# A change to a kernel

A Trainium2 kernel in raw Bass. Each change is traced through the code before it is run; then its result is given, and at the end why.

## The inputs

From the reference program:

~~~python
D_MODEL = 1024
BATCH = 1
SEQ = 256
DEPTH = 1
CHUNK = 64
Q_BLOCK = 128
TOKEN_BLOCK = 128
EPS = 1e-6
SB_HEADS = 8
SB_HEAD_DIM = 64
SB_WIDTH = SB_HEADS * SB_HEAD_DIM
MLA_HEADS = 8
MLA_NOPE_DIM = 64
MLA_ROPE_DIM = 32
MLA_QK_DIM = MLA_NOPE_DIM + MLA_ROPE_DIM
MLA_V_DIM = 64
MLA_Q_RANK = 384
MLA_KV_RANK = 256
MLA_WIDTH = MLA_HEADS * MLA_V_DIM
ROPE_THETA = 10000.0
MIX_WIDTH = SB_WIDTH + MLA_WIDTH
IN_SPLITS = (SB_WIDTH, 2 * SB_WIDTH, 3 * SB_WIDTH,
             3 * SB_WIDTH + MLA_Q_RANK,
             3 * SB_WIDTH + MLA_Q_RANK + MLA_KV_RANK)
IN_PROJ_WIDTH = 3 * SB_WIDTH + MLA_Q_RANK + MLA_KV_RANK + MLA_ROPE_DIM
PEER_HEADS = 8
PEER_N_KEYS = 128
PEER_N_EXPERTS = PEER_N_KEYS * PEER_N_KEYS
PEER_KEY_DIM = 256
PEER_HALF_DIM = PEER_KEY_DIM // 2
PEER_TOPK = 16
DEPTH_2 = 2
GRID_W = 64
CTX_LEN = 256
FOURIER_WIDTH = D_MODEL // 4
FOURIER_GROUPS = 4
FOURIER_GROUP_DIM = FOURIER_WIDTH // FOURIER_GROUPS
DIFF_WIDTH = D_MODEL - FOURIER_WIDTH
def setup_inputs(seed=0):
    out = dict(first_inputs(seed))
    for name, value in second_inputs(seed + 1).items():
        if name != "x":
            out[name + "_2"] = value
    return out
def setup_inputs(seed=0):
    import zlib
    import numpy as np
    out = dict(_drawn_inputs(seed))
    spreads = {}
    factors = {'cq_norm': 5.559,
     'ckv_norm': 3.715,
     'q_norm': 4.879,
     'k_norm': 4.94,
     'sb_out_norm': 4.996,
     'mla_out_norm': 5.003,
     'ffn_norm': 8.0,
     'peer_w_q': 4.932,
     'peer_sub_keys': 4.917,
     'peer_u': 5.431,
     'peer_v': 4.919,
     'mix_norm_g_2': 2.792,
     'ev_lambda_q2_2': 8.0,
     'ev_lambda_k2_2': 8.0,
     'ev_subln_g_2': 25.98,
     'od_pw1_b_2': 43.292,
     'od_dw_b_2': 34.499,
     'od_ln_g_2': 91.336,
     'od_ln_b_2': 200.0,
     'od_pw2_b_2': 156.907,
     'ada_b_2': 3.474,
     'ffn_norm_g_2': 8.0,
     'ev_lambda_q1_2': 6.025,
     'ev_lambda_k1_2': 3.77}
    for name, (base, spread) in spreads.items():
        noise = np.random.default_rng([zlib.crc32(name.encode()), seed]).standard_normal(out[name].shape)
        drawn = base * np.exp(spread * noise) if base else spread * noise
        out[name] = __import__('jax').numpy.asarray(drawn.astype(out[name].dtype))
    for name, factor in factors.items():
        out[name] = (out[name] * factor).astype(out[name].dtype)
    return out
~~~

## The kernel

This version passes the check below. Parts that the changes do not touch are left out, as marked.

~~~python
from contextlib import ExitStack
import numpy as np
import concourse.bass as bass
from concourse import mybir
ALU = mybir.AluOpType
ACT = mybir.ActivationFunctionType
F32 = mybir.dt.float32
F32R = mybir.dt.float32r
I32 = mybir.dt.int32
U32 = mybir.dt.uint32
AX = mybir.AxisListType
P = 128
T = 256
TB = T // P
D = 1024
KC = D // P
EPS = 1e-6
H1 = 8
SBD = 64
# ... lines 20 to 24 left out
H2, VD = 6, 128
S2 = 2 * T
# ... lines 27 to 30 left out
PE_CONV = (3, 4, 5, 6, 7)
# ... lines 32 to 37 left out
NB = 4
LAMBDA_INIT = 0.2
FF_PEEL, FF_UNROLL, FF_LOOPS = 3, 4, 4
GB = 4
ROUND = 12582912.0
SB_ADA = 32
def ada_after(i, part):
    n = 4 * i + 2 * part
    return [("ada", n), ("ada", n + 1)] if n < SB_ADA else []
IN_ORDER = (6, 7, 8, 0, 1, 2, 3, 4, 5)
def plan_tiles():
# ... lines 49 to 57 left out
    t += [("eo", c) for c in range(8)]
    for layer in range(2):
        if layer:
            t += [("pw1", c) for c in range(16)] + [("pw2", c) for c in range(8)]
        for f in range(NF):
            t += [("a", layer, f), ("b", layer, f)]
            if f:
                t.append(("d", layer, f - 1))
        t.append(("d", layer, NF - 1))
    return t
def attention_rounds():
    for i in range(H1 + 4):
# ... lines 70 to 82 stand in the diff
        order += [("rep", c)] + ([("pw1", c + 3)] if c + 3 < KC else [])
        if c > PE_CONV[0]:
            order.append(("conv", c - 1))
    return order + [("rep", PE_CONV[-1]), ("conv", PE_CONV[-2]), ("mean", 0), ("conv", PE_CONV[-1])]
def plan_groups():
    uq, ukv = ([(what, tb, hf) for hf in range(2) for tb in range(TB)] for what in ("uq", "ukv"))
    g = [("lam",), ("norm", 0), ("in", 6), ("in", 7), ("in", 8), ("norm", 1), ("in", 0), ("norm", 2)]
    g += uq + [("in", 1)] + ukv + [("in", 2), ("in", 3), ("in", 4), ("in", 5)]
    for i, new, one, two_, three, four in attention_rounds():
        if three is not None:
            g.append(("pT", three))
        if new is not None:
            g.append(("z", new))
        if one is not None:
            g.append(("t", one))
        if new is not None:
            g.append(("qkT", new))
        if one is not None:
            g.append(("s", one))
        if i == H1 + 3:
            g.append(("norm", 3))
    g += [("norm", 4)] + [("wo", c) for c in range(4)]
    g += [("norm", 5)] + [("pq", c) for c in range(8)]
    g += [("ss", tb, q) for tb in range(TB) for q in range(4)]
    g += [("u", c) for c in range(UT // 2)]
    g += [("rt", 0), ("rt", 1)]
    g += [("u", c) for c in range(UT // 2, UT)]
    g += [("g", c) for c in range(T // GB)]
    g += [("vt", q) for q in range(4)]
    g += [("norm", 6)] + [("q", c) for c in range(3)] + [("f", 0), ("norm", 7)]
    g += [("fy", 0), ("fy", 1), ("fz", 0), ("fw", 0)]
# ... lines 114 to 125 stand in the diff
    g += [(what, c) for what, c in conv_order() if what != "rep"]
    g += [("norm", 10)] + [("pw2", c) for c in range(4)]
    g.append(("norm", 11))
    g += [(x, 1, f) for f in range(NF) for x in ("fa", "fb")]
    g.append(("norm", 12))
    return g
TILES = plan_tiles()
GROUPS = plan_groups()
TILE_NO = {name: n for n, name in enumerate(TILES)}
GROUP_NO = {name: n for n, name in enumerate(GROUPS)}
# ... lines 136 to 163 left out
PARAMS = [("attn_norm", 8), ("cq_norm", 3), ("ckv_norm", 2), ("sb_out_norm", 4), ("mla_out_norm", 4),
          ("ffn_norm", 8), ("ada_b", 96), ("mix_norm_g", 16), ("ffn_norm_g", 16), ("subln", 1),
          ("pw1_b", 16), ("dw_w", PE_CONV[0] * CONV), ("dw_p", len(PE_CONV) * TAPG * 4), ("dw_b", 8), ("ln_g", 8), ("ln_b", 8), ("pw2_b", 8),
          ("final_g", 8), ("cc", 16), ("lambdas", 4), ("q_norm", 96), ("k_norm", 96), ("fw", 128)]
CONSTS = [("ident", 128), ("ones", 128), ("iota", 128), ("ntri", 128), ("nones", 128),
# ... lines 169 to 176 left out
def build(nc, d):
    with ExitStack() as ctx:
        def sb(name, shape, dt=F32):
            return ctx.enter_context(nc.sbuf_tensor(name, shape, dt))
        def sem(name):
            return ctx.enter_context(nc.semaphore(name))
# ... lines 183 to 205 left out
        small = sb("small", [P, 64])
# ... lines 207 to 210 left out
        acc = [ctx.enter_context(nc.psum_tensor(f"acc{i}", [P, 512], F32)) for i in range(4)]
# ... lines 212 to 215 left out
        ident, ones, iota = con("ident"), con("ones"), con("iota")
# ... lines 217 to 234 left out
        kpe = a1["kpe"].rearrange("p (b n) -> p b n", b=TB)
# ... lines 236 to 241 left out
        qt = a1["qt"].rearrange("p (b h e) -> p b h e", b=TB, h=H1)
        kt = a1["kt"].rearrange("p (b h e) -> p b h e", b=TB, h=H1)
        vt = a1["vt"].rearrange("p (b h e) -> p b h e", b=TB, h=H1)
# ... lines 245 to 251 left out
        sc = a2["sc"].rearrange("p (b m n) -> p b m n", b=TB, n=NKEY)
        cand = a2["cand"].rearrange("p (h n) -> p h n", h=PH)
        oh = a2["oh"].rearrange("p (n a) -> p n a", a=TOPK)
        a2r = cut([("s", 256), ("iu", 256), ("i", 256), ("b", 128), ("bu", 128), ("ab", 256), ("au", 256),
                   ("out", TB * 384)], base=J * T // 2 + 12288)
# ... lines 257 to 261 left out
        r_out = a2r["out"].rearrange("p (b q n) -> p b q n", b=TB, q=3)
# ... lines 263 to 266 left out
        a3_spec = ([("cst2", c2n), ("ctx", 2048), ("hc", 2048), ("kall", H2 * S2), ("vall", 4 * H2 * VD),
                  ("qf", H2 * T), ("rot", H2 * T), ("fT", 2 * T), ("Y", TB * 512), ("ZT", 2 * T),
                  ("E0", 2 * S2), ("E1", 2 * S2), ("aT", 4 * T), ("oT", H2 * T), ("osq", H2 * T),
                  ("orn", H2 * T), ("mix2", 2048), ("fs", 2 * T), ("fg", 2 * T)])
        a3, a3_at = cut(a3_spec), offsets(a3_spec)[0]
        hch, hcl = (nc.alloc_sbuf_tensor_at(name, [P, KC, T], F32R, offset=arena_at + 4 * a3_at[place][0])
                    for name, place in (("hch", "ctx"), ("hcl", "osq")))
        c2 = {k: a3["cst2"][:, a:b] for k, (a, b) in c2o.items()}
        ctxT = a3["ctx"].rearrange("p (c t) -> p c t", t=T)
        hc = a3["hc"].rearrange("p (c t) -> p c t", t=T)
        kall = a3["kall"].rearrange("p (h s) -> p h s", h=H2)
        vall = a3["vall"].rearrange("p (s n) -> p s n", s=4)
        qf = a3["qf"].rearrange("p (h t) -> p h t", h=H2)
        rot = a3["rot"].rearrange("p (h t) -> p h t", h=H2)
# ... lines 281 to 288 stand in the diff
        fg = a3["fg"].rearrange("p (b t) -> p b t", b=2)
        a4 = cut([("up", KC * UPW), ("cv", 2048), ("cv2", 2048), ("xc", 2048), ("sig", 512),
                  ("diag", len(PE_CONV) * TAPG * P), ("rep", 2 * 4 * REPW)], base=c2n + 4096)
        upad = a4["up"].rearrange("p (c n) -> p c n", c=KC)
        cv = a4["cv"].rearrange("p (c t) -> p c t", t=T)
        cv2 = a4["cv2"].rearrange("p (c t) -> p c t", t=T)
        xc = a4["xc"].rearrange("p (c t) -> p c t", t=T)
# ... lines 296 to 337 left out
        ada_used = sem("ada_used")
        rows_copied = sem("rows_copied")
        columns_made = sem("columns_made")
        ada_ready = sem("ada_ready")
        x_added = sem("x_added")
        v_by_act, v_by_dve = sem("v_by_act"), sem("v_by_dve")
        rotated = sem("rotated")
# ... lines 345 to 352 stand in the diff
        silued = sem("silued")
        final = sem("final")
        o_done, o_moved = sem("o_done"), sem("o_moved")
        mo_done, mo_moved = sem("mo_done"), sem("mo_moved")
        latent_weights = sem("latent_weights")
        gates = sem("gates")
        padded = sem("padded")
        diagonals = sem("diagonals")
# ... lines 361 to 366 left out
        def split_high(n, it=None, per=0):
# ... lines 368 to 372 left out
            nc.scalar.activation(wh[:, q % 2, :], ring[:, s, :], ACT.Copy).then_inc(high_ready, 1)
# ... lines 374 to 388 left out
        def full(eng, name):
            b = GROUP_NO[name] % NB
            if name in LAST_TILE:
                used(eng, LAST_TILE[name])
            else:
                eng.wait_ge(bank_full[b], bank_fills(name))
            return psr[b]
        def drains(ins, name):
            return ins.then_inc(bank_drained[GROUP_NO[name] % NB], 1)
        def drained(eng, name):
            b, u = use(GROUP_NO[name], NB)
            eng.wait_ge(bank_drained[b], u + 1)
# ... lines 401 to 408 left out
            def do(self, ins):
                ins.then_inc(self.s, 1)
                self.n += 1
                self.eng.wait_ge(self.s, self.n)
# ... lines 413 to 479 left out
        def _(pe):
            mm = nc.tensor.matmul
            g_at = [0]
            def bank(name):
                assert GROUPS[g_at[0]] == name, (GROUPS[g_at[0]], name)
                b, u = use(g_at[0], NB)
                g_at[0] += 1
                if u:
                    pe.wait_ge(bank_drained[b], u)
                return psr[b]
            def fills(ins, name):
                ins.then_inc(bank_full[GROUP_NO[name] % NB], 1)
# ... lines 492 to 576 left out
            def columns(pair):
                pe.wait_ge(rows_copied, pair + 1)
                for m in range(2):
                    n = 4 * pair + 2 * m
                    last = mm(acc[0][:, n:n + 2], rows[:, pair % 2, m * P:(m + 1) * P], con("sel"), start=True, stop=True,
                              skip_group_check=True)
# ... lines 583 to 628 left out
            def log_sums(hd):
                ps = bank(("t", hd))
                pe.wait_ge(fails, hd + 1)
# ... lines 632 to 639 left out
            for i, new, one, two_, three, four in attention_rounds():
# ... lines 641 to 676 left out
                if four is not None:
# ... lines 678 to 680 left out
                    outputs(acc[3], lambda tb: vt[:, tb, four, :], two["PT"][:, four % 2, :], four).then_inc(mo_done, 1)
# ... lines 682 to 733 left out
            def expert_out(it=None, first=False):
                for j in range(KC):
# ... lines 736 to 739 left out
                    def products(act_part, weights, start=False, stop=False):
                        for tb in range(TB):
                            for half in range(2):
                                last = mm(acc[2 * tb + half][:, :], act_part[:, j, tb * P:(tb + 1) * P],
                                          weights[:, w, half * 512:(half + 1) * 512], start=start, stop=stop,
                                          skip_group_check=True)
# ... lines 746 to 770 left out
            for tb in range(TB):
                ps = bank(("fy", tb))
                for n, m in enumerate(("dc", "ds")):
                    for c in range(2):
                        last = mm(ps[:, (2 * n + c) * P:(2 * n + c + 1) * P], fT[:, c, tb * P:(tb + 1) * P], c2[m],
                                  start=True, stop=True)
                fills(last, ("fy", tb))
            ps = bank(("fz", 0))
            drained(pe, ("fy", 0))
            drained(pe, ("fy", 1))
            for c in range(2):
                for n, m in enumerate(("ct", "nst")):
                    for tb in range(TB):
                        last = mm(ps[:, c * T:(c + 1) * T], Y[:, tb, (2 * n + c) * P:(2 * n + c + 1) * P],
                                  c2[m][:, tb * T:(tb + 1) * T], start=(n + tb == 0), stop=(n + tb == 2))
            fills(last, ("fz", 0))
            ps = bank(("fw", 0))
            drained(pe, ("fz", 0))
            fw = par("fw").rearrange("p (c n) -> p c n", c=2)
            for g in range(4):
                r, c = 64 * (g % 2), g // 2
                last = mm(ps[r:r + 64, c * T:(c + 1) * T], fw[r:r + 64, c, :], ZT[r:r + 64, c, :],
                          start=True, stop=True)
            fills(last, ("fw", 0))
# ... lines 795 to 797 left out
            banks = [(what, parts, bank((what, "B"))) for what, parts in (("v2", h_parts), ("vc", hc_parts))]
            split_tokens([TILE_NO["ev", m] for m in range(2)], 256,
                         [(ps[:, tb * T:(tb + 1) * T], what, parts, tb) for what, parts, ps in banks for tb in range(TB)])
            split_tokens([TILE_NO["ev", 2 + m] for m in range(4)], 512,
                         [(acc[2 * s + tb][:, :], (s, tb), parts, tb) for s, parts in enumerate((hc_parts, h_parts))
                          for tb in range(TB)])
            pe.wait_ge(rotated, 2)
            for what, i in diff_order():
                hd, tb = i // 2, i % 2
                if what == "s2":
                    for c in range(2):
                        ps = bank(("s2", i, c))
# ... lines 810 to 835 stand in the diff
                ps = bank(("eo", c))
                fills(features(ps, "eo", c, mix2), ("eo", c))
            def ffn(layer):
                per = 3 * FF_UNROLL
                def up(what, f, it, turn=None):
                    n = TILE_NO[what, layer, f]
                    b, ub = use(GROUP_NO["f" + what, layer, f], NB)
                    pe.wait_ge(bank_drained[b], at(it, 2 * FF_UNROLL, lambda g: g // NB, GROUP_NO["f" + what, layer, f]))
                    split_product(n, [(psr[b][:, 0:T], chunk(k), *h_parts(k)) for k in range(KC)], (0,), it=it, per=per, turn=turn)
                def down(f, it):
                    q = NF * layer + f
                    pe.wait_ge(fg_low, q + 1 if it is None else it * FF_UNROLL + (q + 1))
                    split_product(TILE_NO["d", layer, f],
                                  [(acc[c // 2][:, (c % 2) * T:(c % 2 + 1) * T], chunk(c), fgh[:, f % 2, :], fgl[:, f % 2, :])
# ... lines 850 to 862 left out
            def replicas(c):
                n = PE_CONV.index(c)
                drained(pe, ("pw1", c))
                for b in range(4):
                    if n:
                        pe.wait_ge(rep_moved, 4 * (n - 1) + b + 1)
                    for r in range(4):
                        last = mm(acc[b][32 * r:32 * r + 32, 0:REPW], ident[:, 32 * b:32 * b + 32],
                                  upad[:, c, r:r + REPW], start=True, stop=True, skip_group_check=True)
                    last.then_inc(rep_made, 1)
            def packed_conv(c):
                n = PE_CONV.index(c)
                ps = bank(("conv", c))
                pe.wait_ge(rep_moved, 4 * (n + 1))
                for k in range(TAPG):
                    for b in range(4):
                        last = mm(ps[32 * b:32 * b + 32, 0:T], diag[:, n, k, 32 * b:32 * b + 32],
                                  rep[:, n % 2, b, 4 * k:4 * k + T], start=(k == 0), stop=(k == TAPG - 1),
                                  skip_group_check=True)
                fills(last, ("conv", c))
# ... lines 883 to 909 left out
        def _(act):
            st = Steps(act, act_step)
            A = nc.scalar.activation
            def norm(k, src, n, waits, prev=None, piece_ready=None):
# ... lines 914 to 920 left out
                for q in range((n + 1) // 2):
# ... lines 922 to 924 left out
                    A(sq[:, c0 * T:c1 * T], src[:, c0:c1, :], ACT.Square).then_inc(squares, 1)
            def added(n, step=1):
                return lambda q: act.wait_ge(x_added, n + step * (q + 1))
            def rootof(k):
                drained(act, ("norm", k))
                A(rms[:, :], ms[:, :], ACT.Sqrt).then_inc(root, 1)
# ... lines 931 to 939 left out
            drains(A(small[:, 2:4], ps[:, 0:2], ACT.Exp), ("lam",))
            def h_highs(k, turn):
                for q in range(4):
# ... lines 943 to 946 left out
                    A(hh[:, 2 * q:2 * q + 2, :], h[:, 2 * q:2 * q + 2, :], ACT.Copy).then_inc(h_high, 1)
# ... lines 948 to 955 left out
            def latent_ready(what):
                for hf in range(2):
                    for tb in range(TB):
# ... lines 959 to 961 left out
                        else:
                            kv = ps[:, :].rearrange("p (h e) -> p h e", h=4)
                            A(kt[:, tb, 4 * hf:4 * hf + 4, 0:NOPE], kv[:, :, 0:NOPE], ACT.Copy).then_inc(act_step, 1)
                            st.n += 1
                            ins = A(vt[:, tb, 4 * hf:4 * hf + 4, :], kv[:, :, NOPE:2 * NOPE], ACT.Copy)
                        drains(ins, (what, tb, hf))
            def head_roots(n):
                act.wait_ge(head_ms, n + 1)
                A(small[:, 24 + 16 * n:40 + 16 * n], small[:, 8:24], ACT.Sqrt).then_inc(head_root, 1)
            def copy_rows(tiles):
                if tiles:
# ... lines 973 to 977 left out
                    A(rows[:, pair % 2, :], a[:, 0:2 * P], ACT.Copy).then_inc(rows_copied, 1)
            h_highs(0, 0)
            for c in IN_ORDER:
# ... lines 981 to 992 left out
                elif c == 7:
                    A(cq[:, 2, :], ps[:, 0:T], ACT.Copy).then_inc(act_step, 1)
                    st.n += 1
                    ins = A(ckv[:, 0, :], ps[:, T:2 * T], ACT.Copy)
                else:
                    A(ckv[:, 1, :], ps[:, 0:T], ACT.Copy).then_inc(act_step, 1)
                    st.n += 1
                    ins = A(kpe[:, :, :], ps[:, T:T + 64].rearrange("p (b n) -> p b n", b=TB), ACT.Copy)
                drains(ins, ("in", c))
# ... lines 1002 to 1018 left out
            for i, new, one, two_, three, four in attention_rounds():
                if two_ is not None:
                    drained(act, ("t", two_))
                    A(two["dd"][:, two_ % 2, :], two["la"][:, two_ % 2, :], ACT.Exp).then_inc(weights_in, 1)
# ... lines 1023 to 1033 left out
                    drains(ins, ("s", two_))
                if three is not None:
# ... lines 1036 to 1038 left out
                    drains(A(two["PT"][:, three % 2, :], ps[:, 0:ATT], ACT.Copy), ("pT", three))
# ... lines 1040 to 1049 left out
                if new is not None:
                    ps = full(act, ("qkT", new))
                    drains(A(qkT[0:QKD, new, :], ps[0:QKD, :], ACT.Copy), ("qkT", new))
                if three is not None and three % 2:
                    act.wait_ge(o_done, three + 1)
                    A(sbT[:, three // 2, :], acc[1][:, 0:T], ACT.Copy).then_inc(o_moved, 1)
# ... lines 1056 to 1059 left out
                if four is not None and four % 2:
                    act.wait_ge(mo_done, four + 1)
                    A(mlaT[:, four // 2, :], acc[3][:, 0:T], ACT.Copy).then_inc(mo_moved, 1)
# ... lines 1063 to 1070 left out
            for c in range(8):
                highs_after(("pq", 2 * c), ("pq", 2 * c + 1))
                ps = full(act, ("pq", c))
                drains(A(qT[:, 2 * c:2 * c + 2, :], ps[:, :], ACT.Copy), ("pq", c))
            split_high(TILE_NO["u", 0])
            split_high(TILE_NO["u", 1])
            for tb in range(TB):
                for q in range(4):
                    ps = full(act, ("ss", tb, q))
                    drains(A(sc[:, tb, 4 * q:4 * q + 4, :], ps[:, :].rearrange("p (m n) -> p m n", n=NKEY), ACT.Copy),
                           ("ss", tb, q))
            g0, t0 = GROUP_NO["u", 0], TILE_NO["u", 0]
            def activate(it=None, last=0):
                for i in range(NB):
# ... lines 1085 to 1091 left out
                    part = arena[:, at_:at_ + 512] if it is None else arena[:, bass.ds(at_, 512)]
                    A(part, psr[b][:, :], ACT.Gelu).then_inc(bank_drained[b], 1)
            turns = UT // NB
            for tb, (lo, hi) in enumerate(((0, 3), (3, turns // 2))):
# ... lines 1096 to 1098 left out
                A(r_b[:, :, :], r_b[:, :, :], ACT.Exp).then_inc(router_exp, 1)
            for n in range(2):
                ps = full(act, ("rt", n))
                A(rT[:, 3, n * P:(n + 1) * P], ps[:, 2 * P:3 * P], ACT.Copy, scale=-1.0)
                drains(A(rT[:, 0:3, n * P:(n + 1) * P], ps[:, 0:3 * P].rearrange("p (q t) -> p q t", q=3), ACT.Copy),
# ... lines 1104 to 1107 left out
            def weigh(g_no):
# ... lines 1109 to 1112 left out
                A(row, iota, ACT.Abs, scale=-1.0, bias=rT[:, 0, t:t + 1]).then_inc(distances, 1)
                act.wait_ge(distances, g_no + 1)
                A(row, row, ACT.Relu, scale=rT[:, 3, t:t + 1], bias=rT[:, 2, t:t + 1]).then_inc(rows_by_act, 1)
# ... lines 1116 to 1124 left out
            def c_highs(j, it=None):
                a = j * T if it is None else it * (KC * T) + j * T
                part = arena[:, a:a + T] if it is None else arena[:, bass.ds(a, T)]
                A(hh[:, j % KC, :], part, ACT.Copy).then_inc(c_high, 1)
# ... lines 1129 to 1144 left out
            for half in range(2):
                A(vtok[:, half, :], acc[half][:, :], ACT.Copy).then_inc(v_by_act, 1)
# ... lines 1147 to 1150 left out
            for c in range(3):
                highs_after(("eq", 2 * c), ("eq", 2 * c + 1))
                ps = full(act, ("q", c))
                drains(A(qf[:, 2 * c:2 * c + 2, :], ps[:, :].rearrange("p (h t) -> p h t", h=2), ACT.Copy), ("q", c))
# ... lines 1155 to 1158 left out
            drains(A(fT[:, :, :], ps[:, :].rearrange("p (h t) -> p h t", h=2), ACT.Copy), ("f", 0))
            rootof(7)
            for tb in range(TB):
                ps = full(act, ("fy", tb))
                drains(A(Y[:, tb, :], ps[:, :], ACT.Copy), ("fy", tb))
            act.wait_ge(normed, 8)
            A(hch[:, :, :], hc, ACT.Copy).then_inc(hc_high, 1)
            ps = full(act, ("fz", 0))
            drains(A(ZT[:, :, :], ps[:, :].rearrange("p (h t) -> p h t", h=2), ACT.Copy), ("fz", 0))
            ps = full(act, ("fw", 0))
            drains(A(mix2[:, 6:8, :], ps[:, :].rearrange("p (h t) -> p h t", h=2), ACT.Copy), ("fw", 0))
            for c in range(3):
                highs_after(("ek", 2 * c), ("ek", 2 * c + 1))
                ps = full(act, ("k", c))
                drains(A(kall[:, 2 * c:2 * c + 2, T:S2], ps[:, :].rearrange("p (h t) -> p h t", h=2), ACT.Copy), ("k", c))
                ps = full(act, ("kc", c))
                drains(A(kall[:, 2 * c:2 * c + 2, 0:T], ps[:, :].rearrange("p (h t) -> p h t", h=2), ACT.Copy), ("kc", c))
            highs_after(("ev", 0), ("ev", 1))
            for what, s in (("v2", 2), ("vc", 0)):
                ps = full(act, (what, "B"))
                drains(A(vall[:, s:s + 2, 512:768], ps[:, :].rearrange("p (b n) -> p b n", b=2), ACT.Copy), (what, "B"))
            highs_after(("ev", 2), ("ev", 3))
# ... lines 1181 to 1216 stand in the diff
                    n = TILE_NO[name] + 2
                    if n <= TILE_NO["d", layer, NF - 1]:
                        split_high(n, it, per)
                def step(f, it=None):
                    b = GROUP_NO["fa", layer, f] % NB
                    ahead(("a", layer, f), it)
                    used(act, TILE_NO["a", layer, f], it, per)
                    A(fs[:, f % 2, :], psr[b][:, 0:T], ACT.Silu).then_inc(bank_drained[b], 1)
# ... lines 1225 to 1229 left out
                    A(fgh[:, f % 2, :], fg[:, f % 2, :], ACT.Copy).then_inc(fg_high, 1)
# ... lines 1231 to 1233 left out
            norm(8, x[:, :, :], KC, [], prev=("norm", 7), piece_ready=lambda q: drained(act, ("eo", q)))
# ... lines 1235 to 1249 left out
            def replicas(c):
# ... lines 1251 to 1253 left out
                for b in range(4):
                    act.wait_ge(rep_made, 4 * n + b + 1)
                    A(rep[:, n % 2, b, :], acc[b][:, 0:REPW], ACT.Copy).then_inc(rep_moved, 1)
            for what, c in conv_order():
                if what == "pw1":
                    gate_of(c)
                elif what == "rep":
                    replicas(c)
                elif what == "conv":
                    ps = full(act, ("conv", c))
                    drains(A(cv[:, c, :], ps[:, 0:T], ACT.Identity, bias=par("dw_b")[:, c:c + 1]), ("conv", c))
# ... lines 1265 to 1280 left out
        def _(dve):
            V = nc.vector
            st = Steps(dve, dve_step)
            TT, TS, STT = V.tensor_tensor, V.tensor_scalar, V.scalar_tensor_tensor
            def norm(k, n=D):
                ps = full(dve, ("norm", k))
                drains(TS(ms[:, :], ps[:, 0:T], 1.0 / n, EPS, ALU.mult, ALU.add), ("norm", k))
# ... lines 1288 to 1310 left out
            def h_lows(turn):
                for q in range(4):
                    dve.wait_ge(h_high, 4 * turn + q + 1)
                    part = slice(2 * q, 2 * q + 2)
                    TT(hl[:, part, :], h[:, part, :], hh[:, part, :], ALU.subtract).then_inc(h_low, 1)
# ... lines 1316 to 1320 left out
            TT(small[0:64, 0:2], lam[0:64, 0:4:2], lam[0:64, 1:4:2], ALU.mult).then_inc(lam_in, 1)
# ... lines 1322 to 1330 left out
            subln = small[:, 6:7]
# ... lines 1332 to 1354 left out
            for n, (src, gname) in enumerate(((qt, "q_norm"), (kt, "k_norm"))):
                what = ("uq", "ukv")[n]
                for tb in range(TB):
                    for hf in range(2):
                        drained(dve, (what, tb, hf))
# ... lines 1360 to 1367 left out
                TS(hm, hm, 1.0 / QKD, EPS, ALU.mult, ALU.add).then_inc(head_ms, 1)
# ... lines 1369 to 1373 left out
                sn, cs = (sc_[:, q, :, :].unsqueeze(2).broadcast_to([P, TB, H1, 16]) for q in range(2))
# ... lines 1375 to 1379 left out
                TT(x2, rm[:, 2, :, :, :], rm[:, 3, :, :, :], ALU.add).then_inc(qk_ready, 1)
            for i, new, one, two_, three, four in attention_rounds():
                if two_ is not None:
# ... lines 1383 to 1385 left out
                    TT(two["pa"][:, two_ % 2, :], two["dd"][:, two_ % 2, :], mask, ALU.mult).then_inc(sb_probs, 1)
# ... lines 1387 to 1391 left out
                    TS(e[:, P:ATT], e[:, P:ATT], sm(b, 7), None, ALU.mult).then_inc(probs, 1)
                if one is not None:
                    ps = full(dve, ("t", one))
                    drained(dve, ("z", one))
                    drains(TT(two["la"][:, one % 2, :], ps[:, 0:ATT], two["dd"][:, one % 2, :], ALU.add), ("t", one))
                if new is not None:
# ... lines 1398 to 1403 left out
                    TT(two["spm"][:, b, :], sp_, mask, ALU.mult).then_inc(fails, 1)
                    drains(TT(two["dd"][:, b, :], ps[:, 0:ATT], sp_, ALU.subtract), ("z", new))
                if one is not None:
# ... lines 1407 to 1411 left out
                    TS(stat[:, b, 2:4], stat[:, b, 0:2], -QKD ** -0.5, None, ALU.mult).then_inc(neg_max, 1)
# ... lines 1413 to 1416 left out
            for c in range(4):
                ps = full(dve, ("wo", c))
                xs = x[:, 2 * c:2 * c + 2, :]
                drains(TT(xs, ps[:, :].rearrange("p (c t) -> p c t", c=2), xs, ALU.add), ("wo", c))
# ... lines 1421 to 1440 left out
            for tb in range(TB):
# ... lines 1442 to 1465 left out
                TT(r_out[:, tb, 2, :].rearrange("p (h k) -> p h k", h=PH), r_b[:, :, :],
                   small[:, 48:56].unsqueeze(2).broadcast_to([P, PH, TOPK]), ALU.mult).then_inc(routed, 1)
            def modulations():
                dve.wait_ge(columns_made, NADA // 2)
                ada_b = par("ada_b")
                TT(ada[:, :, :], acc[0][:, 0:2 * NADA].rearrange("p (n c) -> p n c", c=2),
                   ada_b.unsqueeze(2).broadcast_to([P, NADA, 2]), ALU.add).then_inc(ada_ready, 1)
# ... lines 1473 to 1483 left out
            def rows_of(t, b):
                TS(oneA[:, b, 0, :], iota, rT[:, 0, bass.ds(t, 1)], rT[:, 2, bass.ds(t, 1)], ALU.is_equal, ALU.mult)
                TT(oneB[:, b, :, :], iota.unsqueeze(1).broadcast_to([P, GB, P]),
                   rT[:, 1, bass.ds(t, GB)].unsqueeze(2).broadcast_to([P, GB, P]), ALU.is_equal).then_inc(rows_by_dve, 1)
            def onto(it, i):
                b = (GROUP_NO["g", 0] + i) % NB
                dve.wait_ge(bank_full[b], it + bank_fills(("g", i)))
                part = act_out[:, :, bass.ds(it * (NB * GB) + i * GB, GB)]
# ... lines 1492 to 1507 left out
            def c_lows(j, it=None):
                a = j * T if it is None else it * (KC * T) + j * T
                part = arena[:, a:a + T] if it is None else arena[:, bass.ds(a, T)]
                dve.wait_ge(c_high, j + 1 if it is None else it * KC + (j + 1))
                TT(hl[:, j % KC, :], part, hh[:, j % KC, :], ALU.subtract).then_inc(c_low, 1)
# ... lines 1513 to 1527 left out
            for half in range(2):
                V.tensor_copy(vtok[:, 2 + half, :], acc[2 + half][:, :]).then_inc(v_by_dve, 1)
            for q in range(4):
                ps = full(dve, ("vt", q))
                xs = x[:, 2 * q:2 * q + 2, :]
                drains(TT(xs, ps[:, :].rearrange("p (c t) -> p c t", c=2), xs, ALU.add), ("vt", q))
# ... lines 1534 to 1540 left out
            for n in range(2):
                for c in range(3):
                    drained(dve, ("qk"[n], c))
                src = (qf, kall[:, :, T:S2])[n]
                for r in range(0, P, 64):
                    V.tensor_copy(rot[r:r + 32, :, :], src[r + 32:r + 64, :, :])
                    ins = V.tensor_copy(rot[r + 32:r + 64, :, :], src[r:r + 32, :, :])
                st.do(ins)
                TT(rot[:, :, :], rot[:, :, :], c2["sin"].unsqueeze(1).broadcast_to([P, H2, T]), ALU.mult)
                st.do(TT(src, src, c2["cos"].unsqueeze(1).broadcast_to([P, H2, T]), ALU.mult))
                ins = TT(src, src, rot[:, :, :], ALU.add)
                ins.then_inc(rotated, 1)
                dve.wait_ge(rotated, n + 1)
            for i in range(2 * H2 + 1):
                if i < 2 * H2:
                    b = i % 2
                    for c in range(2):
                        ps = full(dve, ("s2", i, c))
                        ins = V.reduce_max(sm(b, c), ps[:, :], AX.X)
                    st.do(ins)
                    TS(stat[:, b, 2:4], stat[:, b, 0:2], -SBD ** -0.5, None, ALU.mult).then_inc(neg_max2, 1)
                if i >= 1:
                    n = i - 1
                    b = n % 2
                    drained(dve, ("s2", n, 0))
# ... lines 1566 to 1584 stand in the diff
                for m in range(2):
                    f = 2 * c + m
                    ins = STT(out=x[:, f, :], in0=ps[:, m * T:(m + 1) * T], scalar=mod(0, 2)[:, f:f + 1],
                              in1=x[:, f, :], op0=ALU.mult, op1=ALU.add)
                drains(ins, ("eo", c))
            def ffn(layer):
                per = 3 * FF_UNROLL
                def step(f, it=None):
                    ga, gb = GROUP_NO["fa", layer, f], GROUP_NO["fb", layer, f]
# ... lines 1594 to 1598 left out
                    TT(fg[:, f % 2, :], psr[bb][:, 0:T], fs[:, f % 2, :], ALU.mult).then_inc(bank_drained[bb], 1)
# ... lines 1600 to 1603 left out
                    TT(fgl[:, f % 2, :], fg[:, f % 2, :], fgh[:, f % 2, :], ALU.subtract).then_inc(fg_low, 1)
# ... lines 1605 to 1607 left out
                for f in range(KC):
                    STT(out=x[:, f, :], in0=acc[f // 2][:, (f % 2) * T:(f % 2 + 1) * T],
                        scalar=mod(layer, 5)[:, f:f + 1], in1=x[:, f, :], op0=ALU.mult, op1=ALU.add)\
                        .then_inc(x_added, 1)
            norm(8)
            drained(dve, ("eo", 3))
# ... lines 1614 to 1622 left out
            def gate(c):
                ps = full(dve, ("pw1", c))
                dve.wait_ge(gates, c + 1)
                drains(STT(out=upad[:, c, PADL:PADL + T], in0=ps[:, 0:T], scalar=pb[:, 2 * c:2 * c + 1],
                           in1=csig[:, c % 2, :], op0=ALU.add, op1=ALU.mult), ("pw1", c))
            chunks = range(PE_CONV[0])
            def convolve(k0, k1):
                n = len(chunks)
                with dve.Fori(k0, k1) as k:
                    for i, c in enumerate(chunks):
                        dve.wait_ge(dve_step, k * n + (st.n + i - k0 * n - n + 1))
                        STT(out=cv[:, c, :], in0=upad[:, c, bass.ds(k, T)], scalar=dw[:, bass.ds(k + c * CONV, 1)],
                            in1=cv[:, c, :], op0=ALU.mult, op1=ALU.add).then_inc(dve_step, 1)
# ... lines 1636 to 1638 left out
            for c in chunks:
                drained(dve, ("pw1", c))
                TS(cv[:, c, :], upad[:, c, 0:T], dw[:, c * CONV:c * CONV + 1], par("dw_b")[:, c:c + 1],
                   ALU.mult, ALU.add).then_inc(dve_step, 1)
# ... lines 1643 to 1651 left out
            drains(TS(ms[:, :], ps[:, 0:T], 1.0 / D, None, ALU.mult), ("mean", 0))
# ... lines 1653 to 1671 left out
            for c in range(4):
# ... lines 1673 to 1677 left out
                drains(ins, ("pw2", c))
            for c in range(4):
                drained(dve, ("pw2", c))
                xs = x[:, 2 * c:2 * c + 2, :]
                TT(xs, xs, cv2[:, 2 * c:2 * c + 2, :], ALU.add).then_inc(x_added, 1)
# ... lines 1683 to 1691 left out
        def _(pool):
# ... lines 1693 to 1714 left out
            pool.dma_start(a3["cst2"], d["consts2"]).then_inc(late_loaded, 16)
            pool.dma_start(a3["ctx"], d["ctx"]).then_inc(late_loaded, 16)
# ... lines 1717 to 1720 left out
            drained(pool, ("eo", 3))
            dw = par("dw_p").rearrange("p (c n) -> p c n", c=len(PE_CONV))
            pieces = [(i, k) for i in range(len(PE_CONV)) for k in range(2)]
# ... lines 1724 to 1841 left out
~~~

## The check

Each version is built for the chip and then run in the instruction-level simulator with its race detector on. The run must end, and the outputs must be finite and agree with the reference within bounds. A version can fail by a data race, a semaphore race, a deadlock, NaN or inf, wrong values, a read of memory that it has not written, or a refusal by the build. The simulator fills memory that was never written with NaN and refuses most reads of bytes that still belong to an earlier tile.

## Change 1, to the kernel above

~~~diff
--- before.py
+++ after.py
@@ -70,13 +70,15 @@
         yield i, (i if i < H1 else None), (i - 1 if 1 <= i <= H1 else None), (i - 2 if 2 <= i < H1 + 2 else None),\
             (i - 3 if 3 <= i < H1 + 3 else None), (i - 4 if i >= 4 else None)
 def diff_order():
-    for i in range(2 * H2 + 3):
+    for i in range(2 * H2 + 5):
         if i < 2 * H2:
             yield "s2", i
         if 2 <= i < 2 * H2 + 2:
             yield "aT", i - 2
-        if i >= 3 and i % 2 == 0:
+        if i % 2 == 0 and 4 <= i < 2 * H2 + 3:
             yield "o2", (i - 4) // 2
+        if i % 2 == 0 and i >= 6:
+            yield "sums", (i - 6) // 2
 def conv_order():
     order = [("pw1", c) for c in range(PE_CONV[0] + 3)]
     for c in PE_CONV[:-1]:
@@ -114,12 +116,8 @@
     for c in range(3):
         g += [("k", c), ("kc", c)]
     g += [("v2", "B"), ("vc", "B")]
-    for what, i in diff_order():
-        if what == "s2":
-            g += [("s2", i, 0), ("s2", i, 1)]
-        else:
-            g.append((what, i))
-    g += [("sn", p) for p in range(3)] + [("eo", c) for c in range(4)]
+    g += [("s2", i, c) for i in range(2 * H2) for c in range(2)]
+    g += [("rt2", p) for p in range(3)] + [("eo", c) for c in range(4)]
     g.append(("norm", 8))
     g += [(x, 0, f) for f in range(NF) for x in ("fa", "fb")]
     g.append(("norm", 9))
@@ -281,8 +279,11 @@
         fT = a3["fT"].rearrange("p (c t) -> p c t", c=2)
         Y = a3["Y"].rearrange("p (b n) -> p b n", b=TB)
         ZT = a3["ZT"].rearrange("p (c t) -> p c t", c=2)
-        E01 = [a3[k].rearrange("p (b s) -> p b s", b=2) for k in ("E0", "E1")]
-        aT = a3["aT"].rearrange("p (s t) -> p s t", s=4)
+        E01 = [[a3[k][:, b * S2:(b + 1) * S2] for b in range(2)] + [a3[last]]
+               for k, last in (("E0", "fs"), ("E1", "fg"))]
+        aT = [a3["aT"].rearrange("p (s t) -> p s t", s=4), a3["rot"][:, 0:4 * T].rearrange("p (s t) -> p s t", s=4)]
+        osq = a3["osq"].rearrange("p (h t) -> p h t", h=H2)
+        roots = a3["orn"].rearrange("p (n t) -> p n t", t=P)
         oT = a3["oT"].rearrange("p (h t) -> p h t", h=H2)
         mix2 = a3["mix2"].rearrange("p (c t) -> p c t", t=T)
         fs = a3["fs"].rearrange("p (b t) -> p b t", b=2)
@@ -345,8 +346,9 @@
         values_in = sem("values_in")
         neg_max2 = sem("neg_max2")
         diff_probs = sem("diff_probs")
-        o_squares = sem("o_squares")
-        o_root = sem("o_root")
+        aT_made, aT_moved = sem("aT_made"), sem("aT_moved")
+        o2_made, o2_moved = sem("o2_made"), sem("o2_moved")
+        o_summed, o_means, o_root, o_spread = sem("o_summed"), sem("o_means"), sem("o_root"), sem("o_spread")
         mixed2 = sem("mixed2")
         conv_sum = sem("conv_sum")
         centred = sem("centred")
@@ -810,26 +812,33 @@
                         fills(mm(ps[:, :], qf[64 * c:64 * c + 64, hd, tb * P:(tb + 1) * P],
                                  kall[64 * c:64 * c + 64, hd, :], start=True, stop=True), ("s2", i, c))
                 elif what == "aT":
-                    ps = bank(("aT", i))
+                    if i == 0:
+                        pe.wait_ge(values_in, 4)
+                    if i >= 2:
+                        pe.wait_ge(aT_moved, i - 1)
                     pe.wait_ge(diff_probs, i + 1)
                     for s in range(4):
-                        last = nc.tensor.transpose(ps[:, s * P:(s + 1) * P], E01[0][:, i % 2, s * P:(s + 1) * P],
-                                                   ident)
-                    fills(last, ("aT", i))
+                        last = nc.tensor.transpose(acc[i % 2][:, s * P:(s + 1) * P], E01[0][i % 3][:, s * P:(s + 1) * P], ident)
+                    last.then_inc(aT_made, 1)
+                elif what == "o2":
+                    if i >= 2:
+                        pe.wait_ge(o2_moved, i - 1)
+                    pe.wait_ge(aT_moved, 2 * i + 2)
+                    for s in range(4):
+                        last = mm(acc[2 + i % 2][:, 0:T], vall[:, s, i * VD:(i + 1) * VD], aT[i % 2][:, s, :],
+                                  start=(s == 0), stop=(s == 3), skip_group_check=True)
+                    last.then_inc(o2_made, 1)
                 else:
-                    ps = bank(("o2", i))
-                    drained(pe, ("aT", 2 * i))
-                    drained(pe, ("aT", 2 * i + 1))
-                    if i == 0:
-                        pe.wait_ge(values_in, 4)
-                    for s in range(4):
-                        last = mm(ps[:, 0:T], vall[:, s, i * VD:(i + 1) * VD], aT[:, s, :],
-                                  start=(s == 0), stop=(s == 3))
-                    fills(last, ("o2", i))
+                    pe.wait_ge(o2_moved, i + 1)
+                    for tb in range(TB):
+                        n = T + 2 * (2 * i + tb)
+                        last = mm(acc[2][:, n:n + 2], osq[:, i, tb * P:(tb + 1) * P], ones[:, 0:2], start=True, stop=True,
+                                  skip_group_check=True)
+                    last.then_inc(o_summed, 1)
             for p_ in range(3):
-                ps = bank(("sn", p_))
-                pe.wait_ge(o_squares, p_ + 1)
-                fills(mm(ps[:, :], ones, a3["osq"][:, p_ * 512:(p_ + 1) * 512], start=True, stop=True), ("sn", p_))
+                ps = bank(("rt2", p_))
+                pe.wait_ge(o_spread, p_ + 1)
+                fills(mm(ps[:, :], ones, a3["orn"][:, p_ * 512:(p_ + 1) * 512], start=True, stop=True), ("rt2", p_))
             pe.wait_ge(mixed2, 3)
             drained(pe, ("fw", 0))
             for c in range(4):
@@ -1181,36 +1190,31 @@
             used(act, TILE_NO["ev", 5])
             for s in range(4):
                 A(vall[:, s, 0:512], acc[s][:, :], ACT.Copy).then_inc(values_in, 1)
-            for i in range(2 * H2 + 3):
-                if i < 2 * H2:
+            for what, i in diff_order():
+                if what == "s2":
                     b = i % 2
                     act.wait_ge(neg_max2, i + 1)
                     for c in range(2):
                         ps = full(act, ("s2", i, c))
-                        if i >= 2 and c == 0:
-                            full(act, ("aT", i - 2))
-                            act.wait_ge(diff_probs, i - 1)
-                        drains(A(E01[c][:, b, :], ps[:, :], ACT.Exp, scale=SBD ** -0.5,
+                        if i >= 3 and c == 0:
+                            act.wait_ge(aT_made, i - 2)
+                            act.wait_ge(diff_probs, i - 2)
+                        drains(A(E01[c][i % 3], ps[:, :], ACT.Exp, scale=SBD ** -0.5,
                                  bias=sm(b, 2 + c), accum_out=sm(b, 4 + c)), ("s2", i, c))
-                if 2 <= i < 2 * H2 + 2:
-                    n = i - 2
-                    ps = full(act, ("aT", n))
-                    if n >= 2:
-                        full(act, ("o2", n // 2 - 1))
-                    drains(A(aT[:, :, (n % 2) * P:(n % 2 + 1) * P], ps[:, :].rearrange("p (s t) -> p s t", s=4),
-                             ACT.Copy), ("aT", n))
-                if i >= 3 and i % 2 == 0:
-                    hd = (i - 4) // 2
-                    ps = full(act, ("o2", hd))
-                    drains(A(oT[:, hd, :], ps[:, 0:T], ACT.Copy), ("o2", hd))
-            drained(act, ("o2", H2 - 1))
-            drained(act, ("o2", H2 - 2))
-            pieces = [slice(p_ * 512, (p_ + 1) * 512) for p_ in range(3)]
-            for piece in pieces:
-                A(a3["osq"][:, piece], a3["oT"][:, piece], ACT.Square).then_inc(o_squares, 1)
-            for p_, piece in enumerate(pieces):
-                drained(act, ("sn", p_))
-                A(a3["orn"][:, piece], a3["osq"][:, piece], ACT.Sqrt).then_inc(o_root, 1)
+                    if i == 2 * H2 - 1:
+                        nc.scalar.preload_act_table_set("sqrt_and_others")
+                elif what == "aT":
+                    act.wait_ge(aT_made, i + 1)
+                    if i >= 4:
+                        act.wait_ge(o2_made, i // 2 - 1)
+                    A(aT[i // 2 % 2][:, :, (i % 2) * P:(i % 2 + 1) * P],
+                      acc[i % 2][:, :].rearrange("p (s t) -> p s t", s=4), ACT.Copy).then_inc(aT_moved, 1)
+                elif what == "o2":
+                    act.wait_ge(o2_made, i + 1)
+                    A(osq[:, i, :], acc[2 + i % 2][:, 0:T], ACT.Square)
+                    A(oT[:, i, :], acc[2 + i % 2][:, 0:T], ACT.Copy).then_inc(o2_moved, 1)
+            act.wait_ge(o_means, 1)
+            A(small[:, 20:32], small[:, 8:20], ACT.Sqrt).then_inc(o_root, 1)
             def ffn(layer):
                 per = 3 * FF_UNROLL
                 def ahead(name, it):
@@ -1566,19 +1570,22 @@
                     drained(dve, ("s2", n, 1))
                     st.do(V.reciprocal(stat[:, b, 6:8], stat[:, b, 4:6]))
                     st.do(TT(sm(b, 7), sm(b, 7), lam_s, ALU.mult))
-                    e0, e1 = E01[0][:, b, :], E01[1][:, b, :]
+                    e0, e1 = E01[0][n % 3], E01[1][n % 3]
                     st.do(TS(e1, e1, sm(b, 7), None, ALU.mult))
                     STT(out=e0, in0=e0, scalar=sm(b, 6), in1=e1, op0=ALU.mult, op1=ALU.subtract)\
                         .then_inc(diff_probs, 1)
+            dve.wait_ge(o_summed, H2)
+            TS(small[:, 8:20], acc[2][:, T:T + 4 * H2:2], 1.0 / VD, EPS, ALU.mult, ALU.add).then_inc(o_means, 1)
+            dve.wait_ge(o_root, 1)
+            st.do(V.reciprocal(small[:, 20:32], small[:, 20:32]))
             for p_ in range(3):
-                ps = full(dve, ("sn", p_))
-                drains(TS(a3["osq"][:, p_ * 512:(p_ + 1) * 512], ps[:, :], 1.0 / VD, EPS, ALU.mult, ALU.add),
-                       ("sn", p_))
+                part = slice(4 * p_, 4 * p_ + 4)
+                TT(roots[:, part, :], ident.unsqueeze(1).broadcast_to([P, 4, P]),
+                   small[:, 20 + 4 * p_:24 + 4 * p_].unsqueeze(2).broadcast_to([P, 4, P]), ALU.mult).then_inc(o_spread, 1)
             for p_ in range(3):
                 piece = slice(p_ * 512, (p_ + 1) * 512)
-                dve.wait_ge(o_root, p_ + 1)
-                st.do(V.reciprocal(a3["orn"][:, piece], a3["orn"][:, piece]))
-                STT(out=a3["mix2"][:, piece], in0=a3["oT"][:, piece], scalar=subln, in1=a3["orn"][:, piece],
+                ps = full(dve, ("rt2", p_))
+                STT(out=a3["mix2"][:, piece], in0=a3["oT"][:, piece], scalar=subln, in1=ps[:, :],
                     op0=ALU.mult, op1=ALU.mult).then_inc(mixed2, 1)
             for c in range(4):
                 ps = full(dve, ("eo", c))
~~~

### Trace

1. Hunks in order.
 - `diff_order` now runs i = 0..16. It yields s2 (i < 12), aT i-2 (2..13), o2 for even i 4..14, and sums for even i 6..16.
 - `plan_groups` drops the aT and o2 groups. It lists 24 s2 groups, then three `("rt2", p)` in place of `("sn", p)`, then four eo groups.
 - The views change: a third E buffer lies in fs and fg, a second aT in rot, and `osq` and `roots` are views of osq and orn.
 - Semaphores aT_made/moved, o2_made/moved, o_summed, o_means, o_root and o_spread replace o_squares and the old o_root.
 - PE: aT goes to acc[i%2], o2 to acc[2+i%2][:, 0:T], sums to acc[2] from column T, and rt2 to the rotating psr banks.
 - ACT: Exp uses three buffers. Square and Copy read acc, a sqrt table is preloaded, and Sqrt runs on small[:, 20:32].
 - DVE: the mean goes to small[:, 8:20], then a reciprocal, diagonals into orn, and mix2 from the rt2 banks.

2. Do the views fit? rot has H2*T = 1536 columns and aT[1] takes 4*T = 1024. fs and fg have 2*T = 512 = S2. orn has 1536 = 12*128. All fit. ACT first writes rot at aT 2, after `act.wait_ge(aT_made, 3)`. PE passed `pe.wait_ge(rotated, 2)` before any transpose, so DVE's use of rot is over.

3. osq also holds hcl, which spans 2048 columns from osq into orn. The first Square into osq is at o2 0 on ACT, after `used(act, TILE_NO["ev", 5])` and the values copies. By then PE has consumed the low parts in the value products. orn is written by DVE only after o_summed.

4. E ring. At s2 3 ACT waits `aT_made` ≥ 1 and `diff_probs` ≥ 1 and then writes buffer 0, last used by i = 0. At s2 11 it waits for 9, and buffer 2 was last used by i = 8. The transposes have read e0, and e1 was read by the STT that increments diff_probs. The statistic columns still alternate by two: s2 i+2 writes `sm(b, 4 + c)` after neg_max2 i+3. DVE issues that increment at its iteration i+2, after iteration i+1 handled n = i, whose first steps close with `st.do`. `sm(b, 6)` is rewritten only for n = i+2. The last reader of columns 4:6 is the reciprocal, so the ring holds.

5. aT on PE: i = 0 waits values_in 4, so acc[0..3] have been read. i = 2 waits aT_moved 1, and i = 11 waits 10. On ACT, aT 4 waits o2_made 1, which frees aT[0]. aT 11 waits o2_made 4; head 5 uses aT[1], last read by head 3, the fourth head. That agrees.

6. o2 and sums, in PE order. i = 4: o2 0 (acc[2]). i = 6: o2 1 (acc[3]), then sums 0 waiting o2_moved 1. i = 8: o2 2 (acc[2], after o2_moved 1 and aT_moved 6), then sums 1 waiting `o2_moved` ≥ 2. Does sums 1 meet ACT in acc[2]? ACT moved head 1 before it moved aT 5, so o2_moved is already 2 and sums 1 does not wait. Meanwhile o2_made 3 lets ACT run Square and Copy on acc[2][:, 0:T], while PE writes acc[2][:, 260:264]. The bytes are disjoint, but the bank and quadrants are the same and nothing orders the two. The Trainium skill's PSUM page states that a TensorE write and a ScalarE read of one bank and quadrant collide even at disjoint columns. This is a possible conflict; i = 12 repeats it with o2 4 and sums 3.

7. Could a start flag destroy data? `start=True` clears bits over the bank but not data, as the PSUM page has it. Each sums matmul is a complete group, and the o2 accumulation before it has ended on the same queue. The values survive.

8. Values. sums: out[t, n] is the sum over partitions of osq, at n = 256 + 2*(2i+tb), the last pair at 278..279. The read `T:T + 4 * H2:2` takes 12 columns, 256..278. `roots` spreads column 4p+j onto block j of piece p, and ones against that diagonal gives the reciprocal root by token. Piece p of oT is heads 2p and 2p+1 in the same order, so the arithmetic is right. small[:, 8:32] was last shown in use in the head-root phase, long finished.

9. DVE chain: `o_summed` 6, then o_means 1, ACT's Sqrt, o_root 1, `st.do` on the reciprocal, and o_spread 1..3. PE waits o_spread p+1. No cycle arises so far.

10. Now the rotating banks. `bank(name)` waits `pe.wait_ge(bank_drained[b], u)` whenever u > 0, and `drains` increments that semaphore. Removed aT and o2 groups took their drains with them, and the s2 Exp still drains. The old sn groups were drained by `drains(TS(...), ("sn", p_))`, which is removed. What drains rt2? The reader is `ps = full(dve, ("rt2", p_))` followed by `STT(... in1=ps[:, :] ...).then_inc(mixed2, 1)`. It increments only mixed2. The fill on PE increments bank_full. No printed line drains rt2.

11. Follow the count, taking `use(n, NB)` as bank n % 4 and turn n // 4, as `GROUP_NO[name] % NB` and `g // NB` show. Let G be the number of rt2 0. rt2 0, 1 and 2 take G..G+2, each in a bank whose earlier s2 group was drained. eo 0 is G+3, in the fourth bank, and passes. eo 1 is G+4, the bank of rt2 0, with u = G//4 + 1. The drains there stand at G//4, since rt2 0 gave none. PE waits in `bank(("eo", 1))` for ever. DVE then stops in `full(dve, ("eo", 1))`, and no later increment can reach PE, because every later drain of that bank needs a later fill by PE.

12. Could a left-out line supply the drain? Lines 136 to 163 are not shown, but `bank` waits whenever u > 0, as at eo 1, and the only rt2 consumer is printed whole.

13. Weighing. The missing bank_drained increment stops every schedule at eo 1. The unordered acc[2] access in step 6 comes earlier, but it touches disjoint bytes and counts only if the detector judges by bank at that moment. The certain fault ranks first, so the forecast is a hang of PE at the second output-projection group, with a PSUM bank conflict as the alternative.

Verdict before the run: it deadlocks (chance of passing: 3 in 100).

### Result

The version failed with a data race.

~~~text
PsumBankConflict: PSUM bank conflict (core 0): Activation READ(acc2) and the earlier PE WRITE(acc2) both use PSUM bank 6, partitions 0-31, and nothing orders them: the earlier instruction is PE instruction #7602 and engine Activation is only synchronized with PE instructions through #7600.
Prior Instruction I-5362 :  PE Matmult out=[dt.float32@acc2_set+262:[[512, 128], [1, 2]]] in=[dt.float32@cst_set+128:[[1074, 128], [1, 2]], dt.float32@arena_set+22144:[[32768, 128], [1, 128]]] start_tensor_calc=True stop_tensor_calc=True tile_size=(128, 128) tile_position=(0, 0)  update:S[o_summed]++1
Current Instruction I-9656 : ACT Activation wait:S[o2_made]>=3 out=[dt.float32@arena_set+22272:[[32768, 128], [1, 256]]] in=[dt.float32@acc2_set:[[512, 128], [1, 256]], 0, 1, 0] func=ActivationFunctionType.Square 
~~~

## Trying a fix

Step 6 found it: column 262 is `sums` 1, tb 1, PE #7602; the Square waits `o2_made` >= 3, through #7600. Issuing each `sums` before that step's `o2` puts it behind the awaited count. Steps 10 and 11 hold too: rt2 needs drains.

~~~diff
--- before.py
+++ after.py
@@ -76,8 +76,8 @@
         if 2 <= i < 2 * H2 + 2:
             yield "aT", i - 2
+        if i % 2 == 0 and i >= 6:
+            yield "sums", (i - 6) // 2
         if i % 2 == 0 and 4 <= i < 2 * H2 + 3:
             yield "o2", (i - 4) // 2
-        if i % 2 == 0 and i >= 6:
-            yield "sums", (i - 6) // 2
 def conv_order():
     order = [("pw1", c) for c in range(PE_CONV[0] + 3)]
@@ -840,5 +840,6 @@
                 pe.wait_ge(o_spread, p_ + 1)
                 fills(mm(ps[:, :], ones, a3["orn"][:, p_ * 512:(p_ + 1) * 512], start=True, stop=True), ("rt2", p_))
-            pe.wait_ge(mixed2, 3)
+            for p_ in range(3):
+                drained(pe, ("rt2", p_))
             drained(pe, ("fw", 0))
             for c in range(4):
@@ -1586,6 +1587,6 @@
                 piece = slice(p_ * 512, (p_ + 1) * 512)
                 ps = full(dve, ("rt2", p_))
-                STT(out=a3["mix2"][:, piece], in0=a3["oT"][:, piece], scalar=subln, in1=ps[:, :],
-                    op0=ALU.mult, op1=ALU.mult).then_inc(mixed2, 1)
+                drains(STT(out=a3["mix2"][:, piece], in0=a3["oT"][:, piece], scalar=subln, in1=ps[:, :],
+                           op0=ALU.mult, op1=ALU.mult), ("rt2", p_))
             for c in range(4):
                 ps = full(dve, ("eo", c))
~~~

`sums` h-1 waits `o2_moved` >= h, so ACT has left acc[2]; `o2` h follows on PE, and its `o2_made` count orders the next Square after both. Each rt2 STT now drains its bank, so eo 1 can start, and PE's three `drained` waits replace the `mixed2` wait. The risks are a left-out waiter on `mixed2`, unlikely because the printed reader of mix2 is PE, and an arena overlap that the earlier failure hid. Chance of passing: 85 in 100.

The patched version passed the check.

The run confirms that the reordered `sums` and the rt2 drains pass together; no run tested the drain hunk alone, and the patched version was not run on a chip. The patch cures the fault. The new order makes no `o2` wait for a count that it did not wait for before, since `aT_moved` already held each `o2` until the previous head was moved. "Issuing each `sums` before that step's `o2`" is not true of `sums` 5, which has none: `o2_moved` 6 and `o_summed` order it. `mixed2` keeps no printed user.

## Why change 1 failed

The deciding rule is the message's, by bank and partitions; the Trainium skill's PSUM page agrees that disjoint columns of one bank and quadrant collide.

Before the change `o2` and `sn` took rotating banks: `bank` made PE wait for `bank_drained` before it wrote a bank again, so no product landed in a bank still being read. The change moved `o2` and the sums to `acc`, and the `o2_moved` waits that it put in place of that protection leave `sums` 1 and 3 unordered against ACT's reads of heads 2 and 4.

A chip is exposed too: the page says that a collision raises an error and that a colliding read mostly gets wrong data. No run shows whether these two overlap in time.

The trace in hindsight. Step 6 found the exact pair and cited the right rule. Step 13 then went wrong. It said the access "counts only if the detector judges by bank at that moment" and ranked it below the stall at eo 1.

That assumed, unchecked, that the conflict depends on timing. The message reports that "nothing orders them", a property of the semaphores. `last.then_inc(o2_made, 1)` stands on the `o2` matmul, which in the failing version came before sums 1 on the queue, and sums 1 waits for head 1 only, so no schedule orders the pair. It was as certain as the stall and is met at loop value 8, well before eo 1.

The stall of steps 10 and 11 is a second fault by the printed code, not run because the race stopped the simulation. The patched version removes it with `drains` on the rt2 `STT`; `drained(pe, ("rt2", p_))` on PE only takes the place of the `mixed2` wait.

To carry over. When a change lets two engines use one PSUM bank, check that semaphores order each access of the one against each access of the other to that bank and quadrant, whatever the columns. A pair left unordered by the waits is a certain report, to be ranked by where it is met in the program.
